# A change to a kernel

A Trainium2 kernel in Tile. Each change is traced through the code before it is run; then its result is given, and at the end why.

## The inputs

From the reference program:

~~~python
D_MODEL = 1024
BATCH = 1
SEQ = 128
DEPTH = 2
DEC_BATCH = 1
DEC_SEQ = 256
PAST_LEN = 128
GRID_W = 64
D_MIX = 1024
EPS = 1e-6
ROPE_THETA = 10000.0
NEG_INF = -1e30
N_MOD = 9
D_FF = 2816
QBLOCK = 128
H_A = 4
KV_A = 2
G_A = H_A // KV_A
HD_A = 64
WINDOW_A = 128
BLOCK_A = 128
H_B = 4
DK_B = 64
DV_B = 64
CHUNK_B = 16
H_C = 4
Q_LORA_C = 256
KV_LORA_C = 128
NOPE_C = 64
ROPE_C = 32
V_C = 64
POOL_WINDOWS = (2, 4, 8, 16)
POOL_GROUPS = 4
POOL_CH = 64
SPLIT_SIZES = (H_A * HD_A, KV_A * HD_A, KV_A * HD_A,
               H_B * DK_B, H_B * DV_B, H_B * DK_B, H_B * DK_B, H_B * DV_B,
               Q_LORA_C, KV_LORA_C, ROPE_C,
               POOL_GROUPS * POOL_CH)
SPLIT_POINTS = tuple(int(s) for s in np.cumsum(SPLIT_SIZES)[:-1])
D_IN = int(sum(SPLIT_SIZES))
kernel_name = "hybrid_prefix_diffusion_trunk_step"
~~~

The reference program's inputs, by name, type and shape:

~~~text
x_prompt: float32 [1, 128, 1024]
x_sample: float32 [1, 256, 1024]
c: float32 [1, 1024]
c_ctx: float32 [1024]
cache_attn_k: float32 [1, 2, 2, 128, 64]
cache_attn_v: float32 [1, 2, 2, 128, 64]
state_hgrn: float32 [1, 2, 2, 4, 64, 64]
cache_mla_ckv: float32 [1, 2, 128, 128]
cache_mla_krope: float32 [1, 2, 128, 32]
w_ada: float32 [2, 1024, 9216]
b_ada: float32 [2, 9216]
norm_sub: float32 [2, 3, 1024]
w_ffn_gate: float32 [2, 2, 1024, 2816]
w_ffn_up: float32 [2, 2, 1024, 2816]
w_ffn_down: float32 [2, 2, 2816, 1024]
w_in: float32 [2, 1024, 2464]
w_out: float32 [2, 1024, 1024]
attn_sink: float32 [2, 4]
hgrn_lb_logits: float32 [2, 2, 256]
hgrn_out_norm: float32 [2, 64]
mla_q_norm: float32 [2, 256]
mla_kv_norm: float32 [2, 128]
mla_w_uq: float32 [2, 256, 384]
mla_w_ukv: float32 [2, 128, 512]
pool_w: float32 [2, 4, 64, 64]
pool_scale: float32 [2, 256]
final_norm: float32 [1024]
~~~

## The kernel

This version passes the check below. Parts that the changes do not touch are left out, as marked.

~~~python
import numpy as np
import concourse.bass as bass
import concourse.tile as tile
from concourse import mybir
from concourse._compat import with_exitstack
F32 = mybir.dt.float32
F32R = mybir.dt.float32r
U8 = mybir.dt.uint8
AF = mybir.ActivationFunctionType
ALU = mybir.AluOpType
AX = mybir.AxisListType
PSUM = bass.MemoryType.PSUM
P = 128
D = 1024
KD = D // P
TP, TS = 128, 256
T = TP + TS
NL = 2
NF = 22
HF = NF // 2
EPS = 1e-6
NEG = -1e30
SIDE = [
    [("DVE", 0, 4, 7, 12), ("DVE", 0, 3, 13, 18), ("DVE", 0, 5, 19, 24), ("DVE", 0, 7, 25, 30), ("DVE", 0, 6, 31, 37),
     ("PE", 0, 2, 0, 9)],
    [("DVE", 0, 8, 2, 10), ("DVE", 1, 1, 11, 16), ("DVE", 1, 0, 17, 23), ("DVE", 1, 2, 24, 30), ("DVE", 1, 4, 31, 37)],
    [("DVE", 1, 3, 8, 13), ("DVE", 1, 7, 14, 19), ("DVE", 1, 6, 20, 26), ("DVE", 1, 5, 27, 34)],
    [("DVE", 1, 8, 1, 9)]]
BLOCKS = ("ff", "fb", "bg", "bq", "ckv", "cq", "aq", "akv", "dh", "bi")
HALVES = [(n, c) for n in BLOCKS for c in range(2)]
OUT_PARTS = ((4, 5, 6, 7), (2, 3, 0, 1))
LOGEXP = "natural_log_exp_and_others"
O1, O2 = 8, 8 + TP + 8
PADT = O2 + TS + 8
@with_exitstack
def trunk(ctx, tc, a):
    nc = tc.nc
    V, S, G, PE = nc.vector, nc.scalar, nc.gpsimd, nc.tensor
    const = ctx.enter_context(tc.tile_pool(name="const", bufs=1))
    sb = ctx.enter_context(tc.tile_pool(name="sb", bufs=1))
    ps = ctx.enter_context(tc.tile_pool(name="ps", bufs=1, space=PSUM))
    cnt = [0]
    def nm(s):
        cnt[0] += 1
        return f"{s}_{cnt[0]}"
    def dbank(s):
        return ps.tile([P, 512], F32, tag="d", name=nm(s), bufs=2)
    def bank(s):
        return ps.tile([P, 512], F32, tag="b", name=nm(s), bufs=2)
    def hbank(s):
        return ps.tile([P, 2, 512], F32, tag="hb", name=nm(s), bufs=1)
    def xbank(s):
        return ps.tile([P, 2, 512], F32, tag="xb", name=nm(s), bufs=1)
    NSLOT = {"H": 14, "M": 8, "S": 8}
    WIDTH = {"H": 2 * T, "M": 2 * T, "S": 512}
    def slot(grp, s, *shapes, dt=F32):
        t, o, out = sb.tile([P, WIDTH[grp]], dt, tag=grp, name=nm(s), bufs=NSLOT[grp]), 0, []
        for sh in shapes:
            n = int(np.prod(sh))
            v = t[:, o:o + n]
            if len(sh) == 2:
                v = v.rearrange("p (a b) -> p a b", a=sh[0])
            elif len(sh) == 3:
                v = v.rearrange("p (a b c) -> p a b c", a=sh[0], b=sh[1])
            out.append(v)
            o += n
        assert o <= WIDTH[grp], (s, o)
        return out if len(out) > 1 else out[0]
    def one(s, dt=F32):
        return sb.tile([P, T], dt, tag="one", name=nm(s), bufs=4)
    def tiny(grp, s, n):
        return sb.tile([P, 8], F32, tag="tiny" + grp, name=nm(s), bufs=7)[:, :n]
    def cload(name, shape):
        t = const.tile(list(shape), F32, tag="c_" + name, name="c_" + name)
        nc.sync.dma_start(out=t, in_=a[name])
        return t
    NX = T + 2
    hh = const.tile([P, KD, NX], F32R, tag="hh", name="hh")
    hl = const.tile([P, KD, NX], F32R, tag="hl", name="hl")
    cT = cload("cT", [P, KD, 2])
    cpad = const.tile([P, KD, 32], F32, tag="cpad", name="cpad")
    V.memset(cpad, 0.0)
    S.activation(cpad[:, :, 0:2], cT, AF.Silu)
    ones = const.tile([P, P], F32, tag="ones", name="ones")
    V.memset(ones, 1.0)
    epsb = const.tile([P, 1], F32, tag="epsb", name="epsb")
    V.memset(epsb, EPS)
    mods = [const.tile([P, 72, 2], F32, tag=f"mod{l}", name=f"mod{l}") for l in range(NL)]
    def load_w(src, s):
        t = sb.tile([P, 1024], F32, tag="raw", name=nm("raw" + s), bufs=5)
        n = src.shape[-1]
        nc.sync.dma_start(out=t[:, :n], in_=src)
        return t[:, :n]
    def ada_end(l, n, acc):
        row = sb.tile([P, 256], F32, tag="adarow", name=nm("adarow"), bufs=1)
        V.tensor_copy(row, acc[:, :256])
        tr = bank("adat")
        for j in range(2):
            PE.transpose(tr[:, j * P:(j + 1) * P], row[:, j * P:(j + 1) * P], ident)
        V.tensor_tensor(
            mods[l][:, n * 8:(n + 1) * 8, :].rearrange("p (g j) t -> p j g t", g=4),
            tr[:, :256].rearrange("p (j g t) -> p j g t", j=2, g=4)[:, :, :, 0:2],
            bada[:, l, n * 8:(n + 1) * 8].rearrange("p (g j) -> p j g", g=4).unsqueeze(3).to_broadcast([P, 2, 4, 2]),
            op=ALU.add)
    def ada_load(l, n, k):
        return load_w(a["w_ada"][l, k * P:(k + 1) * P, n * D:(n + 1) * D], "ada")
    def ada_pe(l, n):
        acc = bank("ada")
        for k in range(KD):
            t = ada_load(l, n, k)
            for g in range(4):
                PE.matmul(acc[32 * g:32 * g + 32, :256], cpad[:, k, :], t[:, g * 256:(g + 1) * 256],
                          start=(k == 0), stop=(k == KD - 1))
            yield
        ada_end(l, n, acc)
        yield
    requests = {}
    def requests_of():
        for v in range(2):
            for z in range(2):
                t = slot("S", "req", (512,))
                nc.sync.dma_start(out=t, in_=a["c"][v:v + 1, z * 512:(z + 1) * 512].to_broadcast([P, 512]))
                S.activation(t, t, AF.Silu)
                requests[v, z] = t
        yield
    def ada_dve(l, n):
        sums = sb.tile([P, KD, 2, 2], F32, tag="adasum", name=nm("adasum"), bufs=2)
        for k in range(KD):
            t = load_w(a["w_adaT"][l, n, k], "ada")
            for v in range(2):
                for z in range(2):
                    V.scalar_tensor_tensor(xbank("junk")[:, 0, :], t[:, z * 512:(z + 1) * 512], 1.0, requests[v, z],
                                           op0=ALU.mult, op1=ALU.mult, accum_out=sums[:, k, v, z:z + 1])
            if k == KD - 1:
                m = mods[l][:, n * 8:(n + 1) * 8, :]
                V.tensor_tensor(m, sums[:, :, :, 0], sums[:, :, :, 1], op=ALU.add)
                V.tensor_tensor(m, m, bada[:, l, n * 8:(n + 1) * 8].unsqueeze(2).to_broadcast([P, KD, 2]), op=ALU.add)
            yield
    def coef(l, s):
        m = mods[l]
        at = const.tile([P, KD, 2], F32, tag=f"A{l}{s}", name=f"A{l}{s}")
        V.scalar_tensor_tensor(
            at, m[:, (3 * s + 1) * 8:(3 * s + 2) * 8, :], 1.0,
            norms[:, l, s, :].unsqueeze(2).to_broadcast([P, KD, 2]), op0=ALU.add, op1=ALU.mult)
        return at, m[:, 3 * s * 8:(3 * s + 1) * 8, :]
    def gate(l, s):
        gt = const.tile([P, KD, 2], F32, tag=f"G{l}{s}", name=f"G{l}{s}")
        V.tensor_scalar(gt, mods[l][:, (3 * s + 2) * 8:(3 * s + 3) * 8, :], 1.0 if s == 1 else 0.5, None, op0=ALU.mult)
        return gt
    def split_w(raw, s):
        n = raw.shape[-1]
        hi = sb.tile([P, 1024], F32R, tag="hi", name=nm("hi" + s), bufs=5)[:, :n]
        lo = sb.tile([P, 1024], F32R, tag="lo", name=nm("lo" + s), bufs=4)[:, :n]
        S.activation(hi, raw, AF.Copy)
        V.tensor_tensor(lo, raw, hi, op=ALU.subtract)
        return hi, lo
    def weights(src, s):
        return split_w(load_w(src, s), s)
    def mm3(out, w, o, x, first, last):
        wh, wl = w[0][:, o:o + P], w[1][:, o:o + P]
        PE.matmul(out, wh, x[0], start=first, stop=False)
        PE.matmul(out, wh, x[1], start=False, stop=False)
        PE.matmul(out, wl, x[0], start=False, stop=last)
    def split_act(src, hi, lo):
        S.activation(hi, src, AF.Copy)
        V.tensor_tensor(lo, src, hi, op=ALU.subtract)
    def rstd_of(dst, acc, n):
        S.activation(dst, acc, AF.Ln, bias=epsb, scale=1.0 / n)
        S.activation(dst, dst, AF.Exp, scale=-0.5)
        return dst
    class Sumsq:
        def __init__(self, apart=0):
            self.n, self.apart = 0, apart
        def add(self, k):
            if self.n == 0:
                self.acc = one("ssq")
                S.activation(self.acc, x[k], AF.Square)
            else:
                sq = one("sq")
                S.activation(sq, x[k], AF.Square)
                if self.n < KD - self.apart:
                    (V if self.n == KD - 1 else G).tensor_tensor(self.acc, self.acc, sq, op=ALU.add)
                self.last = sq
            self.n += 1
        def end(self):
            b = bank("ms")
            PE.matmul(b[:, :T], ones, self.acc, start=True, stop=not self.apart)
            if self.apart:
                PE.matmul(b[:, :T], ones, self.last, start=False, stop=True)
            return rstd_of(sb.tile([P, T], F32, tag="rstd", name=nm("rstd"), bufs=1), b[:, :T], D)
    def log_exp():
        tc.keep_in_program_order(S.preload_act_table_set(LOGEXP))
    def act_table(f):
        tc.keep_in_program_order(S.preload_act_table(f))
    GROUPS = ((0, slice(0, TP)), (1, slice(TP, T)))
    def shift(bt):
        S.activation(hh[:, :, T:], bt, AF.Copy)
        V.tensor_tensor(hl[:, :, T:], bt, hh[:, :, T:], op=ALU.subtract)
    def scaled(k, at):
        for g, cs in GROUPS:
            S.activation(hh[:, k, cs], x[k][:, cs], AF.Copy, scale=at[:, k, g:g + 1])
            V.scalar_tensor_tensor(hl[:, k, cs], x[k][:, cs], at[:, k, g:g + 1], hh[:, k, cs],
                                   op0=ALU.mult, op1=ALU.subtract)
    def normed(dst, b, rstd, f, ps=slice(0, P)):
        sh = tiny("s", "sh", 2)
        V.tensor_copy(sh[ps], b[ps, T:NX])
        V.tensor_tensor(dst[ps], b[ps, :T], rstd[ps], op=ALU.mult)
        for g, cs in GROUPS:
            S.activation(dst[ps, cs], dst[ps, cs], f, bias=sh[ps, g:g + 1])
    def add_x(k, b, gt):
        for g, cs in GROUPS:
            V.scalar_tensor_tensor(x[k][:, cs], b[:, cs], gt[:, k, g:g + 1], x[k][:, cs], op0=ALU.mult, op1=ALU.add)
    def ffn(l, i, rstd, ab, nxt, side, hook=None):
        side = side()
        gt = None
        ssq = Sumsq(int(l == NL - 1 and i == 1))
        h = [None] * KD
        def hidden(k):
            t, xr = slot("M", "h", (2, T), dt=F32R), one("xr")
            at, bt = ab
            for g, cs in GROUPS:
                V.scalar_tensor_tensor(xr[:, cs], x[k][:, cs], at[:, k, g:g + 1], rstd[:, cs],
                                       op0=ALU.mult, op1=ALU.mult)
                S.activation(t[:, 0, cs], xr[:, cs], AF.Identity, bias=bt[:, k, g:g + 1])
                V.scalar_tensor_tensor(t[:, 1, cs], xr[:, cs], bt[:, k, g:g + 1], t[:, 0, cs],
                                       op0=ALU.add, op1=ALU.subtract)
            h[k] = (t[:, 0, :], t[:, 1, :])
        for half in range(2):
            act = []
            for fi in range(HF):
                f = half * HF + fi
                w = [weights(a["w_gu"][l, i, f, :, z * D:(z + 1) * D], "gu") for z in range(2)]
                bg, bu = dbank("g"), dbank("u")
                early = f < 4
                order = [(z, k) for z in range(2) for k in range(KD)]
                if f == 0:
                    order.sort(key=lambda zk: zk[1])
                for z, k in order:
                    mm3((bg, bu)[z][:, :NX if early else T], w[z], k * P,
                        (hh[:, k, :], hl[:, k, :]) if early else h[k], k == 0, k == KD - 1)
                g, u = one("g"), one("u")
                if early:
                    sh = tiny("s", "sh", 2)
                    normed(g, bg, rstd, AF.Silu)
                    V.tensor_copy(sh, bu[:, T:NX])
                    V.tensor_tensor(u, bu[:, :T], rstd, op=ALU.mult)
                    for q, cs in GROUPS:
                        V.scalar_tensor_tensor(u[:, cs], u[:, cs], sh[:, q:q + 1], g[:, cs], op0=ALU.add, op1=ALU.mult)
                    for k in range(f * KD // 4, (f + 1) * KD // 4):
                        hidden(k)
                else:
                    S.activation(g, bg[:, :T], AF.Silu)
                    V.tensor_tensor(u, g, bu[:, :T], op=ALU.mult)
                if fi % 2 == 0:
                    ah = slot("H", "ah", (2, T), dt=F32R)
                    al = slot("H", "al", (2, T), dt=F32R)
                act.append((ah[:, fi % 2, :], al[:, fi % 2, :]))
                split_act(u, *act[-1])
                if f == NF - 1:
                    log_exp()
                if hook and f == 2:
                    hook()
                side()
            if gt is None:
                gt = gate(l, 2 * i)
            for j in range(KD):
                b = dbank("dn")
                fi = 0
                for z, n in ((0, 6), (1, 5)):
                    src = a["w_dn"][l, i, half, j]
                    w = weights(src[:, :6 * P] if z == 0 else src[:, 6 * P:], "dn")
                    for o in range(n):
                        mm3(b[:, :T], w, o * P, act[fi], fi == 0, fi == HF - 1)
                        fi += 1
                add_x(j, b, gt)
                if half == 1:
                    nxt(j)
                    ssq.add(j)
                side()
        return ssq
    done = {}
    def wait(*keys):
        while any(k not in done for k in keys):
            yield None
    def run(streams):
        live = [[t0, i, g] for i, (t0, g) in enumerate(streams)]
        while live:
            live.sort(key=lambda e: e[:2])
            e = live[0]
            try:
                d = next(e[2])
            except StopIteration:
                live.pop(0)
                continue
            if d is None:
                later = [o[0] for o in live if o is not e]
                assert later, "streams wait for each other"
                e[0] = max(e[0], min(later)) + 0.01
            else:
                e[0] += d
    def attend(tg, q_of, k_of, v_of, scale, dst, sink=None):
        for blk in range(3):
            kts = [0] if blk == 0 else [1, 2, 3]
            nk = len(kts) * P
            sc = xbank("sc")
            for u in range(2):
                PE.matmul(sc[:, u, :nk], q_of(u, blk), k_of(u, blk), start=True, stop=True)
            if sink is not None and blk > 0:
                cs = slice(P, 2 * P) if blk == 1 else slice(0, P)
                V.tensor_tensor(sc[:, :, cs], sc[:, :, cs],
                                amask[:, blk - 1, :].unsqueeze(1).to_broadcast([P, 2, P]), op=ALU.add)
            mx, ng, sm = (tiny(tg, s, 2) for s in ("mx", "ng", "sm"))
            V.tensor_reduce(mx, sc[:, :, :nk], axis=AX.X, op=ALU.max)
            if sink is not None:
                V.scalar_tensor_tensor(ng, mx, -scale, nsink[:, sink[0], sink[1]], op0=ALU.mult, op1=ALU.min)
            else:
                V.tensor_scalar(ng, mx, -scale, None, op0=ALU.mult)
            p = slot("M", "p", (2, 3 * P))
            for u in range(2):
                S.activation(p[:, u, :nk], sc[:, u, :nk], AF.Exp, scale=scale, bias=ng[:, u:u + 1],
                             accum_out=sm[:, u:u + 1])
            if sink is not None:
                es = tiny(tg, "es", 2)
                V.tensor_tensor(es, ng, sinkb[:, sink[0], sink[1]], op=ALU.add)
# ... lines 325 to 327 left out
            for u in range(2):
                S.activation(p[:, u, :nk], p[:, u, :nk], AF.Copy, scale=sm[:, u:u + 1])
            yield 4.0
            pt = slot("M", "pt", (2, 3 * P))
            for u in range(2):
                tr = bank("tr")
                for i in range(len(kts)):
                    PE.transpose(tr[:, i * P:(i + 1) * P], p[:, u, i * P:(i + 1) * P], ident)
                S.activation(pt[:, u, :nk], tr[:, :nk], AF.Copy)
            bo = bank("po")
            for i, kt in enumerate(kts):
                for u in range(2):
                    PE.matmul(bo[64 * u:64 * u + 64, :P], v_of(u, kt), pt[:, u, i * P:(i + 1) * P],
                              start=(i == 0), stop=(i == len(kts) - 1))
            S.activation(dst(blk), bo[:, :P], AF.Copy)
            yield 2.5
    def mixers(l, rstd, gt, nxt):
# ... lines 345 to 347 left out
        def put(name, v):
            done[name] = True
            res[name] = v
        HELD = [j for j in OUT_PARTS[0] if j in (0, 1, 6, 7)]
        def finish(j, src):
            if j in HELD:
                hi, lo = hh[:, j, :T], hl[:, j, :T]
            else:
                t = slot("M" if j in (4, 5) else "H", "mix", (2, T), dt=F32R)
                hi, lo = t[:, 0, :], t[:, 1, :]
            split_act(src, hi, lo)
            mix[j] = (hi, lo)
            done["mix", j] = True
        lw = sb.tile([P, 1792], F32, tag="lw", name=nm("lw"), bufs=1)
        nc.sync.dma_start(out=lw, in_=a["lw"][l])
        wuq = lw[:, :1024].rearrange("p (c h n) -> p c h n", c=2, h=4)
        wuk = lw[:, 1024:1280].rearrange("p (c n) -> p c n", c=2)
        wuv = lw[:, 1280:1536]
        wpl = lw[:, 1536:].rearrange("p (c n) -> p c n", c=2)
        ssq = Sumsq()
        def dense():
            for n, (name, c) in enumerate(HALVES):
                b = dbank("in")
                w = weights(a["w_in"][l, n], "in")
                for k in range(KD):
                    mm3(b[:, :NX], w, k * P, (hh[:, k, :], hl[:, k, :]), k == 0, k == KD - 1)
                take[name](c, b)
                yield 4.0 if n < 6 else 6.84
            done["in"] = True
            for ph, ks in enumerate(OUT_PARTS):
                for jj in range(4):
                    for z in range(2):
                        j = 2 * jj + z
                        w = weights(a["w_out"][l, ph, jj, :, z * 512:(z + 1) * 512], "out")
                        b = dbank("out")
                        for n, k in enumerate(ks):
# ... lines 384 to 390 left out
        F = [slot("H", "F", (2, T)) for _ in range(2)]
# ... lines 392 to 397 left out
        def take_f(d):
            def f(c, b):
                normed(F[c][:, d, :], b, rstd, AF.Sigmoid)
            return f
        def take_g(c, b):
            g, t, sh = gb[c][:, 0, :], one("g"), tiny("s", "sh", 2)
            V.tensor_copy(sh, b[:, T:NX])
            V.tensor_tensor(t, b[:, :T], rstd, op=ALU.mult)
            for q, cs in GROUPS:
                S.activation(g[:, cs], t[:, cs], AF.Sigmoid, bias=sh[:, q:q + 1])
                V.scalar_tensor_tensor(g[:, cs], t[:, cs], sh[:, q:q + 1], g[:, cs], op0=ALU.add, op1=ALU.mult)
            if c == 1:
                log_exp()
                put("F", True)
        def take_bq(c, b):
            normed(gb[c][:, 1, :], b, rstd, AF.Identity)
            put(("bq", c), True)
        def take_bi(c, b):
            t = one("bi")
            normed(t, b, rstd, AF.Identity)
            if c == 0:
                res["vn"] = slot("H", "vn", (3, 256))
            bt = bank("vn")
            for i in range(3):
                PE.transpose(bt[:, i * P:(i + 1) * P], t[:, i * P:(i + 1) * P], ident)
            S.activation(res["vn"][:, :, c * P:(c + 1) * P], bt[:, :T].rearrange("p (i v) -> p i v", i=3), AF.Copy)
            if c == 1:
                done["vn"] = True
        def take_aq(c, b):
            normed(qa[:, c, :], b, rstd, AF.Identity)
            put(("aq", c), True)
        def take_akv(c, b):
            if c == 0:
                normed(ka[:, :T], b, rstd, AF.Identity)
                put("ak", True)
            else:
                av = one("av")
                normed(av, b, rstd, AF.Identity)
                put("av", av)
        def take_dh(c, b):
            dh, sh = slot("S", "dh", (PADT,)), tiny("s", "sh", 2)
            G.memset(dh, 0.0)
            V.tensor_copy(sh, b[:, T:NX])
            for g, cs in GROUPS:
                d = dh[:, O1:O1 + TP] if g == 0 else dh[:, O2:O2 + TS]
                V.tensor_tensor(d, b[:, cs], rstd[:, cs], op=ALU.mult)
                S.activation(d, d, AF.Identity, bias=sh[:, g:g + 1])
            put(("dh", c), dh)
# ... lines 446 to 462 left out
        def take_cq(c, b):
            if c == 0:
                res["cq"] = slot("M", "cq", (2, T))
            normed(res["cq"][:, c, :], b, rstd, AF.Identity)
            if c == 1:
                done["cq"] = True
        take = {"ff": take_f(0), "fb": take_f(1), "bg": take_g, "aq": take_aq, "akv": take_akv, "bq": take_bq, "bi": take_bi,
                "dh": take_dh, "ckv": take_ckv, "cq": take_cq}
        def halves(t, m):
            v = t.rearrange("p (b z m) -> p b z m", z=2, m=m)
            return v[:, :, 0, :], v[:, :, 1, :]
        def flat(t):
            return t.rearrange("p a b -> p (a b)")
        A, B = slice(P, 2 * P), slice(2 * P, 3 * P)
        Pt, St = slice(0, P), slice(P, T)
        def hgrn(c):
# ... lines 479 to 493 left out
            kd, near = slot("H", "kd", (T,), (2, 96))
            def products(b2, qe, ke, n, flip, at):
                for t3 in range(3):
                    for u in range(2):
                        us = slice(64 * u, 64 * u + 64)
                        for g in range(P // n):
                            o = at(t3, g ^ flip)
                            ks, ts = (t3 * P + n * z for z in (g, g ^ flip))
                            PE.matmul(b2[n * g:n * g + n, u, o:o + n], ke[us, ks:ks + n], qe[us, ts:ts + n],
                                      start=True, stop=True)
# ... lines 504 to 634 left out
        def mla():
# ... lines 636 to 647 left out
            def keys(c):
                out = []
                b = bank("kn")
                PE.matmul(b, wuk[:, c, :], ckv, start=True, stop=True)
                for u in range(2):
                    kc = slot("S", "kc", (512,))
                    V.tensor_copy(kc[kx, :], kr[kx, :])
                    S.activation(kc[:64, :], b[64 * u:64 * u + 64, :], AF.Copy)
                    out.append(kc)
                vc = slot("S", "vc", (4, P))
                b = bank("vc")
                for kt in range(4):
                    PE.matmul(b[:, kt * P:(kt + 1) * P], ckv[:, kt * P:(kt + 1) * P], wuv[:, c * P:(c + 1) * P],
                              start=True, stop=True)
                S.activation(flat(vc), b, AF.Copy)
                return out, vc
            kv = keys(0)
# ... lines 665 to 667 left out
            so = slot("M", "so", (2, T))
            bm = bank("qm")
            for c in range(2):
                S.activation(so[:, c, :], cq[:, c, :], AF.Square)
            V.tensor_tensor(so[:, 0, :], so[:, 0, :], so[:, 1, :], op=ALU.add)
            PE.matmul(bm[:, :T], ones, so[:, 0, :], start=True, stop=True)
            rstd_of(so[:, 0, :], bm[:, :T], 256)
            for c in range(2):
# ... lines 676 to 678 left out
            for c in range(2):
# ... lines 680 to 684 left out
                for u in range(2):
                    b = bank("uq")
                    for cc in range(2):
                        PE.matmul(b[:, :T], wuq[:, cc, 2 * c + u, :], cq[:, cc, :], start=(cc == 0), stop=(cc == 1))
                    S.activation(qc[:, u, :], b[:, :T], AF.Copy)
                rt = slot("S", "rt", (2, TS))
                V.tensor_tensor(rt[kx], qc[ky, :, TP:], trigC[ky, :].unsqueeze(1).to_broadcast([32, 2, TS]), op=ALU.mult)
# ... lines 692 to 694 left out
                yield 3.0
                yield from attend("M", lambda u, blk: qc[:96, u, blk * P:(blk + 1) * P],
                                  lambda u, blk: kc[u][:96, 0:P] if blk == 0 else kc[u][:96, P:],
                                  lambda u, kt: vc[:, kt, u * 64:(u + 1) * 64],
                                  96 ** -0.5, lambda blk: qc[:, 0, blk * P:(blk + 1) * P])
                finish(4 + c, qc[:, 0, :])
        def rope(dst):
            b = bank("rot")
            PE.matmul(b[:, :TS], rotm, dst[:, TP:T], start=True, stop=True)
            t = one("rr")[:, :TS]
            V.tensor_tensor(t, b[:, :TS], sinA, op=ALU.mult)
            V.tensor_tensor(dst[:, TP:T], dst[:, TP:T], cosA, op=ALU.mult)
            V.tensor_tensor(dst[:, TP:T], dst[:, TP:T], t, op=ALU.add)
        def attention():
# ... lines 709 to 716 left out
            yield from wait("av")
            bt = bank("vt")
            for i in range(3):
                PE.transpose(bt[:, i * P:(i + 1) * P], res["av"][:, i * P:(i + 1) * P], ident)
            S.activation(va[:, 0:3, :].rearrange("p i v -> p (i v)"), bt[:, :T], AF.Copy)
            G.dma_start(out=a["o_v"][l], in_=va[:, 0, :])
            yield 1.0
            for c in range(2):
                yield from attend("A", lambda u, blk: qa[64 * u:64 * u + 64, c, blk * P:(blk + 1) * P],
                                  lambda u, blk: ka[64 * u:64 * u + 64, 0:P] if blk == 0 else ka[64 * u:64 * u + 64, P:],
                                  lambda u, kt: va[:, kt, 64 * u:64 * u + 64],
                                  0.125, lambda blk: qa[:, c, blk * P:(blk + 1) * P],
                                  sink=(l, slice(2 * c, 2 * c + 2)))
            if 0 in HELD:
# ... lines 731 to 733 left out
        def pool(c):
            yield from wait(("dh", c))
            dh, d2, d3 = res["dh", c], slot("S", "d2", (PADT,)), slot("S", "d3", (PADT,))
            def win(dst, src, w, s):
                n0, n1 = w, PADT - w
                G.tensor_tensor(dst[:, n0:n1], src[:, n0 - s[0]:n1 - s[0]], src[:, n0 + s[1]:n1 + s[1]], op=ALU.add)
            def mean(t, u):
                us, ns = slice(64 * u, 64 * u + 64), slice(O1, O2 + TS)
                G.tensor_tensor(d2[us, ns], t[us, ns], invc[us, c, ns], op=ALU.mult)
                G.tensor_tensor(d2[us, ns], d2[us, ns], dh[us, ns], op=ALU.subtract)
            win(d2, dh, 1, (1, 0))
            win(d3, d2, 2, (1, 1))
            if c == 1:
                win(d2, d3, 4, (2, 2))
                win(d3, d2, 8, (4, 4))
            mean(d2, 0)
            mean(d3, 1)
            yield 8.0
            b = bank("pl")
            for o, n, r in ((O1, TP, 0), (O2, TS, TP)):
                PE.matmul(b[:, r:r + n], wpl[:, c, :], d2[:, o:o + n], start=True, stop=True)
            S.activation(dh[:, :T], b[:, :T], AF.Copy, scale=pscale[:, l, c:c + 1])
            yield from wait("in")
            finish(6 + c, dh[:, :T])
            yield 1.0
        run([(0.0, dense()), (0.0, hgrn(0)), (60.0, hgrn(1)), (0.0, attention()), (0.0, mla()),
             (0.0, pool(0)), (0.0, pool(1))])
        return ssq
    ident = cload("ident", [P, P])
    first = ada_pe(0, 1)
    for k in range(KD - 1):
        next(first)
    bada = cload("b_ada", [P, NL, 72])
    norms = cload("norm_sub", [P, NL, 3, KD])
    list(first)
    first = ada_pe(0, 0)
    x = []
    for k in range(KD):
        x.append(const.tile([P, T], F32, tag=f"x{k}", name=f"x{k}"))
        nc.sync.dma_start(out=x[k], in_=a["xT"][:, k, :])
        next(first)
    list(first)
    log_exp()
    at, bt = coef(0, 0)
    ssq = Sumsq()
    for k in range(KD):
        scaled(k, at)
        ssq.add(k)
    shift(bt)
    later = {}
    def load_later():
        for name, shape in (("final_norm", [P, KD]), ("blockones", [P, P]), ("rotm", [P, P]), ("cosA", [P, TS]),
                            ("sinA", [P, TS]), ("trigC", [P, TS]), ("amask", [P, 2, P]),
                            ("invc", [P, 2, PADT]), ("sink", [P, NL, 4]), ("lb_logits", [P, NL, 4]),
                            ("hgrn_norm", [P, NL]), ("q_norm", [P, NL, 2]), ("kv_norm", [P, NL]),
                            ("pool_scale", [P, NL, 2])):
            later[name] = cload(name, shape)
        bm, t = const.tile([P, 512], U8, tag="bmask", name="bmask"), slot("S", "bmf", (512,))
        nc.sync.dma_start(out=t, in_=a["bmask"])
        V.tensor_copy(bm, t)
        later["bmask"] = bm
    def lower_bounds():
        lbl = later["lb_logits"]
        def small(s):
            return const.tile([P, NL, 4], F32, tag=s, name=s)
        lbe, lb, lbc, ns = (small(s) for s in ("lbe", "lb", "lbc", "nsink"))
        lbm = const.tile([P, 4], F32, tag="lbm", name="lbm")
        V.tensor_tensor(lbm, lbl[:, 0, :], lbl[:, 1, :], op=ALU.max)
        V.tensor_tensor(lbe, lbl, lbm.unsqueeze(1).to_broadcast([P, NL, 4]), op=ALU.subtract)
        S.activation(lbe, lbe, AF.Exp)
        V.tensor_tensor(lbm, lbe[:, 0, :], lbe[:, 1, :], op=ALU.add)
        V.reciprocal(lbm, lbm)
        V.tensor_tensor(lbe, lbe, lbm.unsqueeze(1).to_broadcast([P, NL, 4]), op=ALU.mult)
        V.tensor_tensor(lb[:, 0, :], lbe[:, 0, :], lbe[:, 0, :], op=ALU.subtract)
        V.tensor_tensor(lb[:, 1, :], lbe[:, 0, :], lbe[:, 1, :], op=ALU.add)
        V.tensor_tensor(lb[:, 1, :], lb[:, 1, :], lbe[:, 0, :], op=ALU.subtract)
        V.tensor_scalar(lbc, lb, -1.0, 1.0, op0=ALU.mult, op1=ALU.add)
        V.tensor_scalar(lb, lb, 2.0 ** -62, None, op0=ALU.max)
        V.tensor_scalar(ns, later["sink"], -1.0, None, op0=ALU.mult)
        later.update(lb=lb, lbc=lbc, nsink=ns)
    def side(units):
        places = [[] for _ in range(NF + 2 * KD)]
        for by, l, n, p0, p1 in units:
            g = (ada_pe if by == "PE" else ada_dve)(l, n)
            for k in range(KD):
                places[p0 + k * (p1 + 1 - p0) // KD].append(g)
            if by == "PE":
                places[p1 + 1].append(g)
        first = min([NF] + [u[3] for u in units if u[0] == "DVE"])
        places[max(first - 2, 0)].insert(0, requests_of())
        todo = iter(places)
        def f():
            for g in next(todo):
                next(g)
        return f
    coefs = {}
    def coefs_of(l, s):
        if (l, s) not in coefs:
            coefs[l, s] = coef(l, s)
        return coefs[l, s]
    def before(l, s):
        def f(j):
            if l < NL:
                at, bt = coefs_of(l, s)
                if j == 0:
                    shift(bt)
                scaled(j, at)
        return f
    rstd = ssq.end()
    act_table(AF.Silu)
    ssq = ffn(0, 0, rstd, (at, bt), before(0, 1), lambda: side(SIDE[0]), load_later)
    lower_bounds()
    fnorm, bones, rotm, cosA, sinA, trigC, amask, invc = (later[s] for s in (
        "final_norm", "blockones", "rotm", "cosA", "sinA", "trigC", "amask", "invc"))
    sinkb, hnorm, qnorm, kvnorm, pscale = (later[s] for s in ("sink", "hgrn_norm", "q_norm", "kv_norm", "pool_scale"))
    bmask, lb, lbc, nsink = (later[s] for s in ("bmask", "lb", "lbc", "nsink"))
    for l in range(NL):
        if l > 0:
            rstd = ssq.end()
            act_table(AF.Silu)
            ssq = ffn(l, 0, rstd, coefs_of(l, 0), before(l, 1), lambda: side(SIDE[2]))
        gt = gate(l, 1)
        rstd = ssq.end()
        act_table(AF.Sigmoid)
        ssq = mixers(l, rstd, gt, before(l, 2))
        rstd = ssq.end()
        act_table(AF.Silu)
        ssq = ffn(l, 1, rstd, coefs_of(l, 2), before(l + 1, 0), lambda: side(SIDE[2 * l + 1]))
    rstd = ssq.end()
    for k in range(KD):
        if k % 2 == 0:
            y = slot("M", "y", (2, T))
        V.scalar_tensor_tensor(y[:, k % 2, :], x[k], fnorm[:, k:k + 1], rstd, op0=ALU.mult, op1=ALU.mult)
        if k % 2 == 1:
            nc.sync.dma_start(out=a["o_y"][:, k - 1:k + 1, :], in_=y)
_OUTS = {
    "o_y": (P, KD, T), "o_k": (NL, P, TP), "o_v": (NL, TP, P), "o_hgrn": (NL, 2, P, 2, 64),
    "o_ckv": (NL, P, TP), "o_kr": (NL, 32, TP),
}
def _swap_cols(w, n):
    return np.concatenate([w[..., n:], w[..., :n]], axis=-1)
def _tables():
    f32 = np.float32
    def angles(dim):
        n = dim // 4
        inv = f32(10000.0) ** (-np.arange(n, dtype=f32) / f32(n))
        t = np.arange(TS)
        return np.concatenate([(t // 64).astype(f32)[:, None] * inv, (t % 64).astype(f32)[:, None] * inv], axis=1)
    c = {}
    ang = angles(64).T
    c["cosA"] = np.tile(np.cos(ang), (4, 1))
    c["sinA"] = np.tile(np.concatenate([-np.sin(ang), np.sin(ang)]), (2, 1))
    ang = angles(32).T
    c["trigC"] = np.concatenate([np.zeros((64, TS)), np.tile(np.cos(ang), (2, 1)), -np.sin(ang), np.sin(ang)])
    i = np.arange(P)
    c["ident"] = np.eye(P)
    c["rotm"] = (i[:, None] == (i[None, :] ^ 32))
    c["blockones"] = (i[:, None] // 64 == i[None, :] // 64)
    c["amask"] = np.stack([np.where(i[None, :] <= i[:, None], 0, NEG), np.where(i[None, :] >= i[:, None], 0, NEG)], 1)
    inv = np.zeros((P, 2, PADT))
    for g, w in enumerate((2, 4, 8, 16)):
        for o, n in ((O1, TP), (O2, TS)):
            t = np.arange(n)
            cnt = np.clip(t - w // 2 + w, 0, n) - np.clip(t - w // 2, 0, n)
            inv[64 * (g % 2):64 * (g % 2) + 64, g // 2, o:o + n] = f32(1) / cnt.astype(f32)
    c["invc"] = inv
    c = {k: np.ascontiguousarray(v, dtype=f32) for k, v in c.items()}
    xr = i[:, None] % 32 ^ i[None, :32]
    near = [np.tile((xr >> n) == 1, (1, 3)) for n in range(1, 5)]
    own = (i[:, None] // 32 == i[None, :] // 32) & (i[:, None] != i[None, :])
    c["bmask"] = np.concatenate(near + [own], axis=1).astype(f32)
    return c
def _layout(x_prompt, x_sample, c, c_ctx, cache_attn_k, cache_attn_v, state_hgrn, cache_mla_ckv, cache_mla_krope,
            w_ada, b_ada, norm_sub, w_ffn_gate, w_ffn_up, w_ffn_down, w_in, w_out, attn_sink, hgrn_lb_logits,
            hgrn_out_norm, mla_q_norm, mla_kv_norm, mla_w_uq, mla_w_ukv, pool_w, pool_scale, final_norm):
    d = {}
    d["xT"] = np.concatenate([x_prompt[0], x_sample[0]]).reshape(T, KD, P).transpose(2, 1, 0)
    d["cT"] = np.stack([c_ctx, c[0]]).reshape(2, KD, P).transpose(2, 1, 0)
    d["w_ada"] = w_ada
    d["w_adaT"] = w_ada.reshape(NL, D, 9, KD, P).transpose(0, 2, 3, 4, 1)
    d["c"] = np.stack([c_ctx, c[0]])
    d["b_ada"] = b_ada.reshape(NL, 72, P).transpose(2, 0, 1)
    d["norm_sub"] = norm_sub.reshape(NL, 3, KD, P).transpose(3, 0, 1, 2)
    d["final_norm"] = final_norm.reshape(KD, P).T
    gu = np.stack([w_ffn_gate, w_ffn_up], axis=2).reshape(NL, 2, 2, KD, P, NF, P)
    d["w_gu"] = gu.transpose(0, 1, 5, 4, 2, 3, 6).reshape(NL, 2, NF, P, 2048)
    dn = w_ffn_down.reshape(NL, 2, 2, HF, P, KD, P)
    d["w_dn"] = dn.transpose(0, 1, 2, 5, 4, 3, 6).reshape(NL, 2, 2, KD, P, HF * P)
    sp = dict(zip(("aq", "ak", "av", "bq", "bi", "ff", "fb", "bg", "cq", "ckv", "ckr", "dh"),
                  np.split(w_in, np.cumsum([256, 128, 128, 256, 256, 256, 256, 256, 256, 128, 32])[:11], axis=2)))
    aq = sp["aq"].reshape(NL, D, 4, 64)[:, :, [0, 2, 1, 3]].reshape(NL, D, 256)
    kr = np.concatenate([sp["ckv"][..., 64:], sp["ckr"], _swap_cols(sp["ckr"], 16)], axis=2)
    def tr(*ws):
        w = np.concatenate(ws, axis=2).reshape(NL, KD, P, -1, P)
        return list(w.transpose(3, 0, 2, 1, 4).reshape(-1, NL, P, 1024))
    cols = {"ff": (sp["ff"],), "fb": (sp["fb"],), "bg": (sp["bg"],), "bq": (sp["bq"],), "aq": (aq,),
            "akv": (sp["ak"], sp["av"]), "ckv": (sp["ckv"], kr), "cq": (sp["cq"],), "dh": (sp["dh"],), "bi": (sp["bi"],)}
    cols = {n: tr(*ws) for n, ws in cols.items()}
    d["w_in"] = np.stack([cols[n][c] for n, c in HALVES], axis=1)
    wo = w_out.reshape(NL, 16, 64, D)
    wo = np.concatenate([wo[:, [0, 2, 1, 3]], wo[:, 4:]], axis=1).reshape(NL, KD, P, 4, 2, P)
    wo = wo.transpose(0, 3, 2, 4, 1, 5)
    d["w_out"] = np.stack([wo[:, :, :, :, list(ks)] for ks in OUT_PARTS], axis=1).reshape(NL, 2, 4, P, 1024)
    d["sink"] = np.broadcast_to(attn_sink[:, [0, 2, 1, 3]], (P, NL, 4))
    d["lb_logits"] = hgrn_lb_logits.reshape(NL, 2, 2, P).transpose(3, 0, 1, 2).reshape(P, NL, 4)
    d["hgrn_norm"] = np.concatenate([hgrn_out_norm, hgrn_out_norm], axis=1).T
    d["q_norm"] = mla_q_norm.reshape(NL, 2, P).transpose(2, 0, 1)
    d["kv_norm"] = mla_kv_norm.T
    uq = mla_w_uq.reshape(NL, 2, P, 4, 96)
    uq = np.concatenate([uq, _swap_cols(uq[..., 64:], 16)], axis=-1).transpose(0, 2, 1, 3, 4).reshape(NL, P, 1024)
    ukv = mla_w_ukv.reshape(NL, P, 4, 128)
    uk, uv = ukv[..., :64].reshape(NL, P, 256), ukv[..., 64:].reshape(NL, P, 256)
    pw = np.zeros((NL, 2, 2, 64, 2, 64), pool_w.dtype)
    for u in range(2):
        pw[:, :, u, :, u, :] = pool_w.reshape(NL, 2, 2, 64, 64)[:, :, u]
    d["lw"] = np.concatenate([uq, uk, uv, pw.reshape(NL, 2, P, P).transpose(0, 2, 1, 3).reshape(NL, P, 256)], axis=2)
    d["pool_scale"] = pool_scale.reshape(NL, 2, P).transpose(2, 0, 1)
    d["kcT"] = cache_attn_k[0].transpose(0, 1, 3, 2).reshape(NL, P, P)
# ... lines 952 to 960 left out
def kernel(**inputs):
# ... lines 962 to 967 left out
    for name, v in laid.items():
        v = np.ascontiguousarray(v)
        arrays["in_" + name] = v
        aps[name] = nc.dram_tensor("in_" + name, v.shape, mybir.dt.from_np(v.dtype), kind="ExternalInput").ap()
    for name, shape in _OUTS.items():
        aps[name] = nc.dram_tensor(name, shape, F32, kind="ExternalOutput").ap()
# ... lines 974 to 979 left out
    st = r["o_hgrn"].reshape(1, NL, 2, 2, 64, 2, 64).transpose(0, 1, 5, 2, 3, 4, 6).reshape(1, NL, 2, 4, 64, 64)
    ckv = r["o_ckv"].transpose(0, 2, 1)[None]
    kr = r["o_kr"].transpose(0, 2, 1)[None]
    out = (y[None, :TP], y[None, TP:], k, v, st, ckv, kr)
    return tuple(np.ascontiguousarray(o) for o in out)
~~~

## The check

Each version is built for the chip and then run in the instruction-level simulator with its race detector on. The run must end, and the outputs must be finite and agree with the reference within bounds. A version can fail by a data race, a semaphore race, a deadlock, NaN or inf, wrong values, a read of memory that it has not written, or a refusal by the build. The simulator fills memory that was never written with NaN and refuses most reads of bytes that still belong to an earlier tile. Tile gives a tile its slot at its first write; tiles of one tag take their slots in the order in which the code first writes them, while other ready work may be reordered; a deadlock over slots is found when the kernel is built.

## Change 1, to the kernel above

~~~diff
--- before.py
+++ after.py
@@ -22,10 +22,11 @@
 NEG = -1e30
 SIDE = [
     [("DVE", 0, 4, 7, 12), ("DVE", 0, 3, 13, 18), ("DVE", 0, 5, 19, 24), ("DVE", 0, 7, 25, 30), ("DVE", 0, 6, 31, 37),
-     ("PE", 0, 2, 0, 9)],
+     ("PE", 0, 2, 3, 11)],
     [("DVE", 0, 8, 2, 10), ("DVE", 1, 1, 11, 16), ("DVE", 1, 0, 17, 23), ("DVE", 1, 2, 24, 30), ("DVE", 1, 4, 31, 37)],
     [("DVE", 1, 3, 8, 13), ("DVE", 1, 7, 14, 19), ("DVE", 1, 6, 20, 26), ("DVE", 1, 5, 27, 34)],
     [("DVE", 1, 8, 1, 9)]]
+NB = 3
 BLOCKS = ("ff", "fb", "bg", "bq", "ckv", "cq", "aq", "akv", "dh", "bi")
 HALVES = [(n, c) for n in BLOCKS for c in range(2)]
 OUT_PARTS = ((4, 5, 6, 7), (2, 3, 0, 1))
@@ -92,7 +93,7 @@
         nc.sync.dma_start(out=t[:, :n], in_=src)
         return t[:, :n]
     def ada_end(l, n, acc):
-        row = sb.tile([P, 256], F32, tag="adarow", name=nm("adarow"), bufs=1)
+        row = sb.tile([P, 256], F32, tag="adarow", name=nm("adarow"), bufs=2)
         V.tensor_copy(row, acc[:, :256])
         tr = bank("adat")
         for j in range(2):
@@ -210,7 +211,7 @@
     def add_x(k, b, gt):
         for g, cs in GROUPS:
             V.scalar_tensor_tensor(x[k][:, cs], b[:, cs], gt[:, k, g:g + 1], x[k][:, cs], op0=ALU.mult, op1=ALU.add)
-    def ffn(l, i, rstd, ab, nxt, side, hook=None):
+    def ffn(l, i, rstd, ab, nxt, side, hook=None, given=()):
         side = side()
         gt = None
         ssq = Sumsq(int(l == NL - 1 and i == 1))
@@ -229,10 +230,13 @@
             act = []
             for fi in range(HF):
                 f = half * HF + fi
-                w = [weights(a["w_gu"][l, i, f, :, z * D:(z + 1) * D], "gu") for z in range(2)]
-                bg, bu = dbank("g"), dbank("u")
                 early = f < 4
                 order = [(z, k) for z in range(2) for k in range(KD)]
+                if f < len(given):
+                    (bg, bu), order = given[f], []
+                else:
+                    w = [weights(a["w_gu"][l, i, f, :, z * D:(z + 1) * D], "gu") for z in range(2)]
+                    bg, bu = dbank("g"), dbank("u")
                 if f == 0:
                     order.sort(key=lambda zk: zk[1])
                 for z, k in order:
@@ -258,7 +262,7 @@
                 split_act(u, *act[-1])
                 if f == NF - 1:
                     log_exp()
-                if hook and f == 2:
+                if hook and f == 4:
                     hook()
                 side()
             if gt is None:
@@ -760,26 +764,59 @@
              (0.0, pool(0)), (0.0, pool(1))])
         return ssq
     ident = cload("ident", [P, P])
-    first = ada_pe(0, 1)
-    for k in range(KD - 1):
-        next(first)
     bada = cload("b_ada", [P, NL, 72])
     norms = cload("norm_sub", [P, NL, 3, KD])
-    list(first)
-    first = ada_pe(0, 0)
-    x = []
+    log_exp()
+    x = [const.tile([P, T], F32, tag=f"x{k}", name=f"x{k}") for k in range(KD)]
+    at, bt = const.tile([P, KD, 2], F32, tag="A00", name="A00"), mods[0][:, 0:8, :]
+    bada1 = const.tile([P, 8], F32, tag="bada1", name="bada1")
+    V.tensor_scalar(bada1, bada[:, 0, 8:16], 1.0, None, op0=ALU.add)
+    hb0, xb0 = hbank("first"), xbank("first")
+    given = [(dbank("g"), dbank("u")), (hb0[:, 0, :], hb0[:, 1, :]), (xb0[:, 0, :], xb0[:, 1, :])]
+    ssq = Sumsq()
+    rstds = []
+    def part_sums(k):
+        acc = bank("ada")
+        for h in range(2):
+            t = load_w(a["w_ada0"][k, h], "ada")
+            for g in range(4):
+                PE.matmul(acc[32 * g:32 * g + 32, :256], cpad[:, 4 * h + g, :], t[:, g * 256:(g + 1) * 256],
+                          start=(h == 0), stop=(h == 1))
+        row = sb.tile([P, 256], F32, tag="adarow", name=nm("adarow"), bufs=2)
+        S.activation(row, acc[:, :256], AF.Copy)
+        return row
+    def part_ends(k, row):
+        tr = bank("adat")
+        for z in range(2):
+            PE.transpose(tr[:, z * P:(z + 1) * P], row[:, z * P:(z + 1) * P], ident)
+        m = sb.tile([P, 2, 2], F32, tag="adam", name=nm("adam"), bufs=2)
+        V.tensor_reduce(m, tr[:, :256].rearrange("p (z g t) -> p z t g", z=2, g=4)[:, :, 0:2, :], axis=AX.X, op=ALU.add)
+        V.tensor_scalar(at[:, k, :], m[:, 0, :], bada1[:, k:k + 1], norms[:, 0, 0, k:k + 1], op0=ALU.add, op1=ALU.mult)
+        scaled(k, at)
+        V.tensor_scalar(bt[:, k, :], m[:, 1, :], bada[:, 0, k:k + 1], None, op0=ALU.add)
+        S.activation(hh[:, k, T:], bt[:, k, :], AF.Copy)
+        V.tensor_tensor(hl[:, k, T:], bt[:, k, :], hh[:, k, T:], op=ALU.subtract)
+    def part_x(k):
+        nc.sync.dma_start(out=x[k], in_=a["xT"][:, k, :])
+        ssq.add(k)
+    row = part_sums(0)
+    part_x(0)
+    part_x(1)
+    part_ends(0, row)
     for k in range(KD):
-        x.append(const.tile([P, T], F32, tag=f"x{k}", name=f"x{k}"))
-        nc.sync.dma_start(out=x[k], in_=a["xT"][:, k, :])
-        next(first)
-    list(first)
-    log_exp()
-    at, bt = coef(0, 0)
-    ssq = Sumsq()
-    for k in range(KD):
-        scaled(k, at)
-        ssq.add(k)
-    shift(bt)
+        if k + 1 < KD:
+            row = part_sums(k + 1)
+        for j in range(2 * k + 2, min(2 * k + 4, KD)):
+            part_x(j)
+        if k == 3:
+            rstds.append(ssq.end())
+            act_table(AF.Silu)
+        w = weights(a["w_gu0"][k], "gu")
+        for f in range(NB):
+            if f == NB // 2 and k + 1 < KD:
+                part_ends(k + 1, row)
+            for z in range(2):
+                mm3(given[f][z][:, :NX], w, (2 * f + z) * P, (hh[:, k, :], hl[:, k, :]), k == 0, k == KD - 1)
     later = {}
     def load_later():
         for name, shape in (("final_norm", [P, KD]), ("blockones", [P, P]), ("rotm", [P, P]), ("cosA", [P, TS]),
@@ -839,9 +876,7 @@
                     shift(bt)
                 scaled(j, at)
         return f
-    rstd = ssq.end()
-    act_table(AF.Silu)
-    ssq = ffn(0, 0, rstd, (at, bt), before(0, 1), lambda: side(SIDE[0]), load_later)
+    ssq = ffn(0, 0, rstds[0], (at, bt), before(0, 1), lambda: side(SIDE[0]), load_later, given)
     lower_bounds()
     fnorm, bones, rotm, cosA, sinA, trigC, amask, invc = (later[s] for s in (
         "final_norm", "blockones", "rotm", "cosA", "sinA", "trigC", "amask", "invc"))
@@ -910,6 +945,8 @@
     d["xT"] = np.concatenate([x_prompt[0], x_sample[0]]).reshape(T, KD, P).transpose(2, 1, 0)
     d["cT"] = np.stack([c_ctx, c[0]]).reshape(2, KD, P).transpose(2, 1, 0)
     d["w_ada"] = w_ada
+    a0 = w_ada[0, :, :2 * D].reshape(2, 4, P, 2, KD, P)[:, :, :, ::-1]
+    d["w_ada0"] = a0.transpose(4, 0, 2, 1, 3, 5).reshape(KD, 2, P, 1024)
     d["w_adaT"] = w_ada.reshape(NL, D, 9, KD, P).transpose(0, 2, 3, 4, 1)
     d["c"] = np.stack([c_ctx, c[0]])
     d["b_ada"] = b_ada.reshape(NL, 72, P).transpose(2, 0, 1)
@@ -917,6 +954,7 @@
     d["final_norm"] = final_norm.reshape(KD, P).T
     gu = np.stack([w_ffn_gate, w_ffn_up], axis=2).reshape(NL, 2, 2, KD, P, NF, P)
     d["w_gu"] = gu.transpose(0, 1, 5, 4, 2, 3, 6).reshape(NL, 2, NF, P, 2048)
+    d["w_gu0"] = gu[0, 0, :, :, :, :NB].transpose(1, 2, 3, 0, 4).reshape(KD, P, NB * 256)
     dn = w_ffn_down.reshape(NL, 2, 2, HF, P, KD, P)
     d["w_dn"] = dn.transpose(0, 1, 2, 5, 4, 3, 6).reshape(NL, 2, 2, KD, P, HF * P)
     sp = dict(zip(("aq", "ak", "av", "bq", "bi", "ff", "fb", "bg", "cq", "ckv", "ckr", "dh"),
~~~

### Trace

1. Hunks in order.
 - `SIDE[0]`: the PE unit for (0, 2) moves from places 0..9 to 3..11. `NB = 3` is added.
 - `ada_end`: `adarow` goes from 1 to 2 bufs.
 - `ffn`: gains `given`. For f < 3 it takes ready PSUM banks and runs no matmul. The hook moves from f 2 to f 4.
 - Prologue: `ada_pe(0, 1)` and `ada_pe(0, 0)` give way to `part_sums`, `part_ends` and `part_x`. These touch A00, `mods[0][:, 0:8]`, `bada1`, `adam`, `adarow`, tags d, hb, xb and b, and `hh`/`hl`.
 - The call of `ffn(0, 0, ...)` now passes `rstds[0]` and `given`.
 - `_layout`: adds `w_ada0` and `w_gu0`.

2. PSUM. Tags d (2 banks), b (2), hb (2) and xb (2) make 8 banks. `given` holds d, hb and xb for the six accumulators, one bank each, so no `start` clears another group's bits. Tag b serves `acc`, `tr` and `ms` in turn, and each is evacuated at once: at k = 3, `acc` of part 4 is copied to `row`, then `ms` is used, then `adat`. The next user of xb is `xbank("junk")`, from place 7. `xb0` is last read at f = 2, so no cycle over slots appears. `dbank` at f = 3 needs the banks of f = 0, whose readers precede it.

3. Values of the new prologue. In `part_sums`, group g lands on partitions 32g and accumulates k-tiles 4h+g over h. `a0` reshapes the rows as (h, g, P) and reverses the two column blocks, so z = 0 is module 1 (scale) and z = 1 is module 0 (shift). After the transpose, column z*128 + 32g + t is reduced over g. `m[:, 0, :]` + (bada + 1), times norm, gives `at`; `m[:, 1, :]` + bada gives the shift. That equals `coef(0, 0)`. Both `tensor_scalar` pointer scalars are fp32 [P, 1], hence of one dtype, as the Trainium skill's VectorE page asks.

4. Is `x[k]` loaded before `scaled(k, at)`? `part_x(0)` and `part_x(1)` run before `part_ends(0)`. Trip k = 0 loads x2 and x3 and ends part 1; trip 1 loads x4 and x5 and ends part 2; trip 2 loads x6 and x7. All eight adds precede `ssq.end()` at k = 3. At k = 7 there is no next part. `hh[:, k, T:]` is written in `part_ends(k)` before the matmuls of tile k. This closes on those lines.

5. `w_gu0` has shape (KD, P, 768), with column (f, z, 128) matching `(2 * f + z) * P`. The largest start is 640, its end 768, inside the 1024-wide `hi`/`lo`. `given[f][z][:, :NX]` is 386 columns, inside 512, and `normed` reads T:NX of it. Fine.

6. Space, in bytes per partition, from printed tags:
 - hh and hl 24704, H 43008, M 24576, S 16384, one 6144;
 - raw 20480, hi 20480, lo 16384, lw 7168, x 12288, running to 191616;
 - tables (ident, blockones, rotm, cosA, sinA, trigC, amask, invc, bmask) 9408, mods 1152, cpad and ones 1536, rstd 1536, old adarow 1024, adasum 256, giving 206528;
 - tiny tags about 670 and small constants about 2000, giving about 209200.
 The change adds 1024 + 64 + 32, for about 210320 against about 208 KiB. It fits on the printed lines; unprinted tags could not be counted.

7. The moved hook. `load_later` at f = 4 takes one S slot, which is released by its copy. `requests_of` sits at place 5 (7 − 2), after it. Consumers of `later` come after `ffn` returns. Closed.

8. The moved PE unit: is module 2 complete where it is read? The reader is `gt = gate(l, 2 * i)` under `if gt is None`, after the fi loop of half 0. For l = 0, i = 0 it reads `mods[0][:, 16:24, :]`. The calls of `side()` before it are fi = 0..10, i.e. places 0 to 10. Places 11..18 are the down projection's j = 0..7, after the gate.

9. The old placement: steps at 0 + k*10//8 = 0, 1, 2, 3, 5, 6, 7, 8, and the ninth `next` at p1 + 1 = 10. That ninth one runs `ada_end`, inside the `side()` call of f = 10, just before the gate.

10. The new placement: 3 + k*9//8 = 3, 4, 5, 6, 7, 8, 9, 10 for k = 0..7. The ninth `next` is at place 12, so `ada_end(0, 2, acc)` is traced in the `side()` of j = 1. Its write of `mods[0][:, 16:24, :]` comes after the gate's read, and also after `add_x(0, b, gt)` and `add_x(1, b, gt)`.

11. Does anyone else write `mods[0][:, 16:24]` earlier? The prologue writes only 0:8 through `bt`. The DVE units from place 7 on write module 4 (32:40), and the others come later. There is no memset of `mods`. Tile orders accesses as traced, so the late write becomes a write-after-read and cannot supply the gate. `mods[0]` is a constant tile that already has its slot through `bt`, so the build has an address for the read and need not object.

12. Consequence: the gate's `tensor_scalar` by 0.5 reads 16 fp32 values per partition that nothing has written. The simulator holds NaN there, so without a stop at the read, `add_x` would carry NaN into `x[0]`. The other deadlines hold: SIDE[1] module 8 ends at 2 + 7*9//8 = 9, SIDE[3] module 8 at 1 + 7*9//8 = 8, both before 10, and `ada_dve` writes in its last step.

13. Weighing. The prologue traces clean and the PSUM hand-over closes. The one fault is certain on every schedule: the gate of the first FFN reads module 2 before `ada_end` at place 12 writes it. The forecast is a failure first met as a read of never-written SBUF, with NaN as its downstream form.

Verdict before the run: it reads memory that it has not written, or goes out of bounds (chance of passing: 3 in 100).

### Result

The version read memory that it had not written, or went out of bounds.

~~~text
RuntimeError: Attempt to read data for sbuf tensor mod0_75 (id: 12) accessed memory that's uninitialized
~~~

## Trying a fix

Step 10 found it: with `("PE", 0, 2, 3, 11)` the write of module 2 falls at place 12, after the gate's read. The message's `mod0_75` is `mods[0]`, read uninitialized. The repair ends the unit by place 10, so p1 must be 9; the start at 3 stays.

~~~diff
--- before.py
+++ after.py
@@ -23,5 +23,5 @@
 SIDE = [
     [("DVE", 0, 4, 7, 12), ("DVE", 0, 3, 13, 18), ("DVE", 0, 5, 19, 24), ("DVE", 0, 7, 25, 30), ("DVE", 0, 6, 31, 37),
-     ("PE", 0, 2, 3, 11)],
+     ("PE", 0, 2, 3, 9)],
     [("DVE", 0, 8, 2, 10), ("DVE", 1, 1, 11, 16), ("DVE", 1, 0, 17, 23), ("DVE", 1, 2, 24, 30), ("DVE", 1, 4, 31, 37)],
     [("DVE", 1, 3, 8, 13), ("DVE", 1, 7, 14, 19), ("DVE", 1, 6, 20, 26), ("DVE", 1, 5, 27, 34)],
~~~

The eight steps go to places 3, 3, 4, 5, 6, 7, 8, 9 and `ada_end` to place 10, traced before the gate. No tile is added. The accumulator holds one of the two `b` banks meanwhile, and no other printed work in that stretch needs `b`. The main risk is a wrong value or race in the new prologue that the stop at the uninitialized read hid; its traced arithmetic and orders look sound. Chance of passing: 90 in 100.

The patched version passed the check.

The pass confirms that ending the PE unit at place 10 cures the fault; the patched version was not run on a chip. It adds no ordering of its own. It gives up the end two places later and doubles up place 3, but keeps the start at 3 and the rest of the change. "so p1 must be 9" is too strict: `p1 + 1` must be at most 10, so 8 would meet the deadline too.

## Why change 1 failed

The deciding rule comes from the code: a PE unit's writing step is its ninth, at `p1 + 1`, and `gate(l, 2 * i)` follows the `side()` call of place 10, so `p1 + 1` must be at most 10. Before the change, p1 = 9 met that limit exactly, with no place to spare. A chip would be harmed too (not run): the gate would scale leftover SBUF contents, and the real values would arrive after their only use.

The trace in hindsight. The forecast was right. Steps 8, 10 and 11 decided it, and they hold: the last call before the gate is place 10, the ninth step is at place 12, and there is no other earlier writer. The space total of step 6 recounts to the same 206528 before the small tiles, but leaves unprinted tags open. The pass of the patched version shows that the layout builds and that the new prologue, the `given` banks, the moved hook and the second `adarow` buffer hold together in the simulator; no run tested one of them alone. It fits step 13's view that only the placement was at fault. The NaN of step 12 was the downstream form; the check stopped at the read instead.

To carry over. When a generator's steps are rescheduled over numbered places, compute the place of its final, writing step (here `p1 + 1`, not `p1`) and compare it with the last place served before the first reader of its result.
